# A change to a kernel

A Trainium2 kernel in Tile. Each change is traced through the code before it is run; then its result is given, and at the end why.

## The inputs

From the reference program:

~~~python
D_MODEL = 1024
BATCH = 1
SEQ = 512
DEPTH = 2
CHUNK = 64
Q_BLOCK = 128
ATT_HEADS = 8
ATT_HEAD_DIM = 64
IDX_HEADS = 8
IDX_DIM = 64
TOPK_MAX = 256
ROPE_THETA = 500000.0
ROPE_FRACTION_DIV = 4
GLA_HEADS = 4
GLA_DK = 128
GLA_DV = 256
GLA_GATE_RANK = 16
GLA_TAU = 16.0
D_FF = 2816
CONV_WIDTH = 3
LN_EPS = 1e-5
DN_ALPHA = (2.0 * DEPTH) ** 0.25
DN_BETA = (8.0 * DEPTH) ** -0.25
ATT_WIDTH = ATT_HEADS * ATT_HEAD_DIM
IDXQ_WIDTH = IDX_HEADS * IDX_DIM
GLA_K_WIDTH = GLA_HEADS * GLA_DK
GLA_V_WIDTH = GLA_HEADS * GLA_DV
IN_SPLITS = (ATT_WIDTH, ATT_WIDTH, ATT_WIDTH,
             IDXQ_WIDTH, IDX_DIM, IDX_HEADS,
             GLA_K_WIDTH, GLA_K_WIDTH, GLA_V_WIDTH, GLA_GATE_RANK, GLA_V_WIDTH,
             D_MODEL, D_MODEL)
IN_WIDTH = sum(IN_SPLITS)
kernel_name = "hybrid_dsa_gla_convffn_deepnorm"
F32 = jnp.float32
_drawn_inputs = setup_inputs
def setup_inputs(seed: int = 0) -> dict:
    key = jax.random.key(seed)
    ks = jax.random.split(key, 20)
    L, D = DEPTH, D_MODEL
    nrm = lambda k, shape, s: jax.random.normal(k, shape, F32) * s
    x = jax.random.normal(ks[0], (BATCH, SEQ, D), F32)
    offs = jax.random.randint(ks[1], (BATCH, 1), 0, 64) * CHUNK
    positions = (offs + jnp.arange(SEQ, dtype=jnp.int32)[None, :]).astype(jnp.int32)
    return {
        "x": x,
        "positions": positions,
        "w_in": nrm(ks[2], (L, D, IN_WIDTH), D ** -0.5),
        "gla_w_gate": nrm(ks[3], (L, GLA_GATE_RANK, GLA_K_WIDTH), GLA_GATE_RANK ** -0.5),
        "gla_b_gate": nrm(ks[4], (L, GLA_K_WIDTH), 0.1) + 1.0,
        "gla_norm_g": 1.0 + nrm(ks[5], (L, GLA_V_WIDTH), 0.02),
        "p_attn": nrm(ks[6], (L, ATT_WIDTH, D), ATT_WIDTH ** -0.5),
        "p_gla": nrm(ks[7], (L, GLA_V_WIDTH, D), GLA_V_WIDTH ** -0.5),
        "w_mix_out": nrm(ks[8], (L, D, D), DN_BETA * D ** -0.5),
        "b_mix_out": nrm(ks[9], (L, D), 0.02),
        "ln1_g": 1.0 + nrm(ks[10], (L, D), 0.02),
        "ln1_b": nrm(ks[11], (L, D), 0.02),
        "w_up": nrm(ks[12], (L, D, 2 * D_FF), D ** -0.5),
        "conv_w": nrm(ks[13], (L, CONV_WIDTH, 2 * D_FF), CONV_WIDTH ** -0.5),
        "conv_b": nrm(ks[14], (L, 2 * D_FF), 0.02),
        "w_down": nrm(ks[15], (L, D_FF, D), DN_BETA * D_FF ** -0.5),
        "ln2_g": 1.0 + nrm(ks[16], (L, D), 0.02),
        "ln2_b": nrm(ks[17], (L, D), 0.02),
    }
def setup_inputs(seed=0):
    import zlib
    import numpy as np
    out = dict(_drawn_inputs(seed))
    spreads = {}
    factors = {'gla_w_gate': 3.309, 'gla_b_gate': 6.229, 'gla_norm_g': 8.0, 'conv_b': 5.879}
    for name, (base, spread) in spreads.items():
        noise = np.random.default_rng([zlib.crc32(name.encode()), seed]).standard_normal(out[name].shape)
        drawn = base * np.exp(spread * noise) if base else spread * noise
        out[name] = __import__('jax').numpy.asarray(drawn.astype(out[name].dtype))
    for name, factor in factors.items():
        out[name] = (out[name] * factor).astype(out[name].dtype)
    return out
~~~

## The kernel

This version passes the check below. Parts that the changes do not touch are left out, as marked.

~~~python
import math
from contextlib import ExitStack
import numpy as np
import concourse.bass as bass
import concourse.bacc as bacc
import concourse.tile as tile
from concourse import mybir
from concourse.masks import make_identity
F32 = mybir.dt.float32
F32R = mybir.dt.float32r
I32 = mybir.dt.int32
AF = mybir.ActivationFunctionType
ALU = mybir.AluOpType
PSUM = bass.MemoryType.PSUM
DRAM = bass.MemoryType.DRAM
D, S, L = 1024, 512, 2
KT = D // 128
TB = S // 128
HEADS, HD = 8, 64
GH, DK, DV = 4, 128, 256
RANK = 16
FF = 2816
NF = FF // 128
TOPK = 128
EPS = 1e-5
ALPHA = (2.0 * L) ** 0.25
IK0 = 32
NSM = IK0 + 64 + 8
THETA = 500000.0
NEG = -1e30
OUT_OF_REACH = -1e38
TAKEN = -3e38
TM_CHUNKS = ["iq", "gk", "gv0", "gv1", "aq", "ak", "av"]
COL = {"aq": 0, "ak": 512, "av": 1024, "iq": 1536, "ik": 2048, "iw": 2112, "gq": 2120, "gk": 2632,
       "gv0": 3144, "gv1": 3656, "glr": 4168, "gr": 4184, "ga": 5208, "gb": 6232}
FM = {"gq": 0, "gr": 4, "ga": 12, "gb": 20, "pgla": 28, "up": 36}
NFM = 36 + 2 * NF
KA = 14
def two_pi_parts():
    parts, rest = [], 2 * math.pi
    for _ in range(3):
        m, e = math.frexp(rest)
        c = math.floor(m * 4096) / 4096 * 2.0 ** e
        parts.append(c)
        rest -= c
    parts.append(float(np.float32(rest)))
    return parts
class Trunk:
    def __init__(self, ctx, tc, a, out):
        self.tc, self.nc, self.a, self.out = tc, tc.nc, a, out
        pool = lambda n, b, **k: ctx.enter_context(tc.tile_pool(name=n, bufs=b, **k))
        self.cst = pool("cst", 1)
        self.lay = pool("lay", 1)
        self.big = pool("big", 21)
        self.half = pool("half", 6)
        self.tiny = pool("tiny", 6)
        self.wraw = pool("wraw", 3)
        self.wsp = pool("wsp", 5)
        self.acc = pool("acc", 4, space=PSUM)
        self.tps = pool("tps", 2, space=PSUM)
        self.sps = pool("sps", 2, space=PSUM)
        self.dram = pool("dram", 1, space=DRAM)
        self.tasks = []
        self.seq = []
        self.nsp = 0
        self.ready = []
        self.uid = 0
    def name(self, p):
        self.uid += 1
        return f"{p}{self.uid}"
    def u(self, dt=F32R, shape=(128, 2, 512)):
        return self.big.tile(list(shape), dt, name=self.name("u"), tag="u")
    def h(self, tag="h", bufs=None):
        return self.half.tile([128, 512], F32, name=self.name(tag), tag=tag, bufs=bufs)
    def small(self, shape, dt=F32, tag="s", bufs=None):
        return self.tiny.tile(list(shape), dt, name=self.name(tag), tag=tag, bufs=bufs)
    def mid(self):
        return self.lay.tile([128, 2, 256], F32R, name=self.name("mid"), tag="mid", bufs=3)
    def bank(self, pool):
        return pool.tile([128, 512], F32, name=self.name("ps"), tag="ps")
    def spawn(self, gen, rate=1):
        t = [gen, rate, False]
        self.tasks.append(t)
        return t
    def step(self, t):
        try:
            next(t[0])
        except StopIteration:
            t[2] = True
            self.tasks.remove(t)
    def tick(self):
        for t in list(self.tasks):
            for _ in range(t[1]):
                if not t[2]:
                    self.step(t)
    def finish(self, *ts):
        while any(not t[2] for t in ts):
            for t in ts:
                if not t[2]:
                    self.step(t)
    def plan(self, key, src, n=1024):
        self.seq.append((key, src, n))
    def pump(self, ahead, parts=None):
        while self.nsp < len(self.seq) and len(self.ready) < ahead:
            key, src, n = self.seq[self.nsp]
            self.nsp += 1
            raw = self.wraw.tile([128, n], F32, name=self.name("raw"), tag="raw")
            self.nc.sync.dma_start(raw.rearrange(src[1], **src[2]) if src[1] else raw, src[0])
            w = self.wsp.tile([128, 2, n], F32R, name=self.name("w"), tag="w")
            with self.tc.high_priority():
                for c in parts or (slice(0, n),):
                    self.split(w[:, 0, c], w[:, 1, c], raw[:, c])
            self.ready.append((key, w))
    def weight(self, key, keep=0):
        self.pump(4 + keep)
        k, w = self.ready.pop(0)
        assert k == key, (k, key)
        return w
    def split(self, hi, lo, src):
        self.nc.scalar.copy(hi, src)
        self.nc.vector.tensor_sub(lo, src, hi.bitcast(F32))
    def mm3(self, out, lh, ll, rh, rl, start, stop):
        mm = self.nc.tensor.matmul
        mm(out, lh, rl, start=start, stop=False)
        mm(out, ll, rh, start=False, stop=False)
        mm(out, lh, rh, start=False, stop=stop)
    def fm_tile(self, w, tok=(0, S), ps=None):
        if ps is None:
            ps = self.bank(self.acc)
        t0, t1 = tok
        for k in range(KT):
            self.mm3(ps[:, t0:t1], w[:, 0, k * 128:(k + 1) * 128], w[:, 1, k * 128:(k + 1) * 128],
                     self.xT[:, k, 0, t0:t1], self.xT[:, k, 1, t0:t1], k == 0, k == KT - 1)
            if k % 2:
                self.tick()
        return ps
    def tm_chunk(self, l, chunk, evac, pairs=((0, 1, 2, 3),), between=None):
        ws = []
        for pair in pairs:
            if ws and between:
                between()
            ps = [self.bank(self.acc) for _ in pair]
            for g in range(4):
                if len(ws) <= g:
                    ws.append(self.weight((l, chunk, g)))
                w = ws[g].rearrange("p z (k n) -> p z k n", k=2)
                for j, tb in enumerate(pair):
                    for kk in range(2):
                        k = 2 * g + kk
                        c = slice(tb * 128, (tb + 1) * 128)
                        self.mm3(ps[j], self.xT[:, k, 0, c], self.xT[:, k, 1, c], w[:, 0, kk], w[:, 1, kk],
                                 k == 0, k == KT - 1)
                    self.tick()
                    if g == 3:
                        with self.tc.high_priority():
                            evac(tb, ps[j])
    def after(self, prev, fn, *a, **k):
        if prev is None:
            return fn(*a, **k)
        with self.tc.issue_after(getattr(prev, "ins", prev)):
            return fn(*a, **k)
    def constants(self):
        nc = self.nc
        c = self.cst
        self.ident = c.tile([128, 128], F32, name="ident")
# ... lines 166 to 174 left out
        self.tri = c.tile([128, 128], F32R, name="tri")
        nc.vector.tensor_copy(self.tri, trif[:, :128])
        self.ends = c.tile([128, 134], F32R, name="ends")
        nc.vector.tensor_copy(self.ends, trif[:, 128:262])
        self.nhalf = c.tile([128, 16], F32, name="nhalf")
        nc.gpsimd.memset(self.nhalf, -0.5)
        self.bias0 = c.tile([128, 128], F32, name="bias0")
        nc.gpsimd.memset(self.bias0, 0.0)
        nc.gpsimd.memset(self.bias0[0:64, 64:128], NEG)
        self.xT = c.tile([128, KT, 2, S], F32R, name="xT")
    def rope_tables(self):
        nc, c = self.nc, self.cst
        v = nc.vector
        pi_ = c.tile([128, TB], I32, name="posi")
        nc.scalar.dma_start(pi_, self.a["positions"])
        pf = self.small([128, TB, 1], tag="pf", bufs=1)
        v.tensor_copy(pf[:, :, 0], pi_)
        inv = self.small([128, 8], tag="inv", bufs=1)
        for i in range(8):
            v.memset(inv[:, i:i + 1], float(np.float32(THETA ** (-i * 2.0 / 16))))
        sh = [128, TB, 8]
        ang, n, kh, kl, r = (self.h()[:, :TB * 8].rearrange("p (t i) -> p t i", t=TB) for _ in range(5))
        v.tensor_tensor(ang, pf.to_broadcast(sh), inv.unsqueeze(1).to_broadcast(sh), ALU.mult)
        magic = 1.5 * 2.0 ** 23
        v.tensor_scalar(n, ang, 1.0 / (2 * math.pi), magic, op0=ALU.mult, op1=ALU.add)
        v.tensor_scalar(n, n, magic, None, op0=ALU.subtract)
        v.tensor_scalar(kh, n, magic * 512, None, op0=ALU.add)
        v.tensor_scalar(kh, kh, magic * 512, None, op0=ALU.subtract)
        v.tensor_sub(kl, n, kh)
        src = ang
        for p in two_pi_parts():
            v.scalar_tensor_tensor(r, kh, -p, src, op0=ALU.mult, op1=ALU.add)
            v.scalar_tensor_tensor(r, kl, -p, r, op0=ALU.mult, op1=ALU.add)
            src = r
        lim = 3.14159250259
        v.tensor_scalar(r, r, lim, -lim, op0=ALU.min, op1=ALU.max)
        self.cos2 = c.tile([128, TB, 1, 16], F32, name="cos2")
        self.sin2 = c.tile([128, TB, 1, 16], F32, name="sin2")
        nc.scalar.activation(self.sin2[:, :, 0, 8:16], r, AF.Sin)
        nc.scalar.activation(kh, r, AF.Sin, scale=0.5)
        v.tensor_scalar(self.sin2[:, :, 0, 0:8], self.sin2[:, :, 0, 8:16], -1.0, None, op0=ALU.mult)
        v.tensor_mul(kl, kh, kh)
        for j in range(2):
            v.tensor_scalar(self.cos2[:, :, 0, j * 8:j * 8 + 8], kl, -2.0, 1.0, op0=ALU.mult, op1=ALU.add)
    def rope(self, x, tb, heads):
        v = self.nc.vector
        sh = [128, heads, 16]
        cs, sn = self.cos2[:, tb].to_broadcast(sh), self.sin2[:, tb]
        p = self.small([128, HEADS, 16], tag="ra", bufs=1)[:, :heads]
        q = self.small([128, HEADS, 16], tag="rb", bufs=1)[:, :heads]
        v.tensor_mul(p, x[:, :, 0:16], cs)
        half = [128, heads, 8]
        v.tensor_mul(q[:, :, 0:8], x[:, :, 8:16], sn[:, :, 0:8].to_broadcast(half))
        v.tensor_mul(q[:, :, 8:16], x[:, :, 0:8], sn[:, :, 8:16].to_broadcast(half))
        v.tensor_add(x[:, :, 0:16], p, q)
    def layer_consts(self, l):
        nc, a = self.nc, self.a
        raw = self.h()
        nc.gpsimd.memset(raw[:96], 0.0)
        for r in (0, 32, 64):
            nc.scalar.dma_start(raw[r:r + RANK + 1, :], a["w_gate"][l])
        self.wgate = self.h("r", 2).bitcast(F32R)
        nc.scalar.copy(self.wgate[:96], raw[:96])
        nc.vector.tensor_sub(self.wgate[64:96], raw[64:96], self.wgate[64:96].bitcast(F32))
        self.normg = self.lay.tile([128, 8], F32, name=self.name("ng"), tag="ng")
        nc.scalar.dma_start(self.normg, a["norm_g"][l])
        self.convw = self.lay.tile([128, 2 * NF, 3], F32, name=self.name("cw"), tag="cw")
        nc.scalar.dma_start(self.convw, a["conv_w"][l])
        self.convb = self.lay.tile([128, 2 * NF], F32, name=self.name("cb"), tag="cb")
        nc.scalar.dma_start(self.convb, a["conv_b"][l])
    def row(self, name, l):
        t = self.u(F32, (128, 1024))
        self.nc.scalar.dma_start(t, self.a[name][l:l + 1, :].to_broadcast([128, 1024]))
        return t
    def rstd(self, var, n):
        v = self.nc.vector
        ve, r, t = (self.small([128, 16], tag="rs")[:, :n] for _ in range(3))
        v.tensor_scalar(ve, var, EPS, None, op0=ALU.add)
        self.nc.gpsimd.tensor_tensor(r, ve, self.nhalf[:, :n], ALU.pow)
        v.tensor_mul(t, r, r)
        v.tensor_mul(t, t, ve)
        v.tensor_scalar(t, t, -0.5, 1.5, op0=ALU.mult, op1=ALU.add)
        v.tensor_mul(r, r, t)
        return r
    def plan_all(self, l):
        a = self.a
        P = self.plan
        fm = lambda m: P((l, "fm", m), (a["w_fm"][l, m], None))
        small = lambda: P((l, "small"), (a["w_small"][l], None), KT * NSM)
        if l == 0:
            small()
        for g in range(4):
            P((l, "iq", g), (a["w_tm"][l, TM_CHUNKS.index("iq"), g], None))
        if l:
            small()
        for c in self.order:
            if c.startswith("gq"):
                fm(FM["gq"] + int(c[2:]))
            else:
                for g in range(4):
                    P((l, c, g), (a["w_tm"][l, TM_CHUNKS.index(c), g], None))
        for k in range(8):
            fm(FM["gr"] + k)
        for what, m in self.MERGE:
            m = int(m)
            if what == "a":
                if m % 2 == 0:
                    P((l, "pattn", m // 2), (a["p_attn"][l, m // 2], None))
                fm(FM["ga"] + m)
            else:
                fm(FM["pgla"] + m)
                fm(FM["gb"] + m)
        for half in range(2):
            for k in range(KT):
                P((l, "wout", half, k), (a["w_mix_out"][l, k * 128:(k + 1) * 128, :], None))
        for m in range(2 * KA):
            fm(FM["up"] + m)
        for n in range(2):
            for g in range(KA // 2):
                src = a["w_down"][l, g * 256:(g + 1) * 256, n * 512:(n + 1) * 512].rearrange("(k p) n -> p k n", p=128)
                P((l, "wdA", n, g), (src, "p (k n) -> p k n", dict(k=2)))
        for m in range(2 * KA, 2 * NF):
            fm(FM["up"] + m)
        for half in range(2):
            for k in range(KA, NF):
                P((l, "wdB", half, k), (a["w_down"][l, k * 128:(k + 1) * 128, :], None))
    order = ["gk", "gq0", "gq1", "gv0", "gq2", "gq3", "gv1", "aq", "ak", "av"]
    def do_small(self, l):
        nc = self.nc
        w = self.weight((l, "small")).rearrange("p z (k m) -> p z k m", k=KT)
        ps = self.bank(self.acc)
        for k in range(KT):
            self.mm3(ps[:NSM], w[:, 0, k], w[:, 1, k], self.xT[:, k, 0], self.xT[:, k, 1], k == 0, k == KT - 1)
        self.sm = self.h()
        nc.scalar.copy(self.sm[:NSM], ps[:NSM])
        gl = self.u(F32R, (128, 512))
        nc.gpsimd.memset(gl[:96].bitcast(F32), 1.0)
        nc.gpsimd.memset(gl[32:64].bitcast(F32), 0.0)
        nc.scalar.copy(gl[:RANK], ps[:RANK])
        nc.scalar.copy(gl[64:64 + RANK], ps[:RANK])
        nc.vector.tensor_sub(gl[32:32 + RANK], ps[:RANK], gl[:RANK].bitcast(F32))
        self.gl = gl
    def decay_task(self):
        nc = self.nc
        self.dec = self.lay.tile([128, GH, 8], F32, name=self.name("dec"), tag="dec")
        ab, mn = [self.u(F32) for _ in range(2)], [self.u(F32) for _ in range(2)]
        last = None
        act = nc.scalar.activation
        for i in range(2):
            for j in range(2):
                tb = 2 * i + j
                z = self.bank(self.sps)
                nc.tensor.matmul(z, self.gl[:96, tb * 128:(tb + 1) * 128], self.wgate[:96],
                                 start=True, stop=True)
                act(ab[i][:, j], z, AF.Abs)
                nc.vector.tensor_scalar(mn[i][:, j], z, 0.0, None, op0=ALU.min)
                yield
            last = self.after(last, act, ab[i], ab[i], AF.Exp, scale=-1.0)
        for i in range(2):
            last = self.after(last, act, ab[i], ab[i], AF.Ln, bias=1.0)
            nc.vector.tensor_sub(mn[i], mn[i], ab[i])
        yield
        tot = self.bank(self.tps)
        self.expE = [self.u(F32) for _ in range(2)]
        for tb in range(TB):
# ... lines 340 to 351 left out
        ps = self.bank(self.tps)
# ... lines 353 to 358 left out
        ps = self.bank(self.tps)
        for tb in range(TB):
# ... lines 361 to 368 left out
        for tb in range(TB):
# ... lines 370 to 372 left out
        ps = self.bank(self.tps)
        for tb in range(TB):
# ... lines 375 to 378 left out
    def roped(self, dst):
        def evac(tb, ps):
            t = self.h()
            self.nc.scalar.copy(t, ps)
            self.rope(t.rearrange("p (h d) -> p h d", h=HEADS), tb, HEADS)
            dst[tb] = t
        return evac
    def headwise(self, ps):
        t = self.u(F32R, (128, HEADS, 2, 64))
        self.split(t[:, :, 0], t[:, :, 1], ps.rearrange("p (h d) -> p h d", h=HEADS))
        return t.rearrange("p h z d -> p h (z d)")
    def transpose_task(self, src, dst, keep):
        for hp in range(4):
            ps = self.bank(self.tps)
            for tb in range(TB):
                self.nc.tensor.transpose(ps[:, tb * 128:(tb + 1) * 128], src[tb][:, hp * 128:(hp + 1) * 128],
                                         self.ident)
            dst.append(keep(ps))
            yield
    def stack(self, ps):
        t = self.u()
        for j in range(2):
            p, o = slice(64 * j, 64 * j + 64), slice(64 - 64 * j, 128 - 64 * j)
            self.nc.scalar.copy(t[p, j], ps[p])
            self.nc.vector.tensor_sub(t[o, j], ps[p], t[p, j].bitcast(F32))
        return t
    def twice(self, ps):
        t, low = self.u(), self.u()
        for j in range(2):
            p, o = slice(64 * j, 64 * j + 64), slice(64 - 64 * j, 128 - 64 * j)
            self.nc.scalar.copy(t[p, j], ps[p])
            self.nc.scalar.copy(t[o, j], ps[p])
            self.nc.vector.tensor_sub(low[p, j], ps[p], t[p, j].bitcast(F32))
            self.nc.gpsimd.dma_start(low[o, j], low[p, j])
        self.kl.append(low)
        return t
    def mm2(self, out, q, k, kl):
        mm = self.nc.tensor.matmul
        mm(out, q, k, start=True, stop=False)
        mm(out, q, kl, start=False, stop=True)
    def index_task(self, iq, deps):
# ... lines 420 to 426 left out
        for qb in range(TB - 1, 0, -1):
            n = 128 * (qb + 1)
            sc = self.lay.tile([128, n], F32, name=self.name("sc"), tag=f"sc{qb}")
# ... lines 430 to 460 left out
        on = [self.u(F32, (128, 2, 2, DV)) for _ in range(2)]
# ... lines 462 to 494 left out
        prev = None
# ... lines 496 to 509 left out
        for tb in range(TB):
# ... lines 511 to 516 left out
    def softmax_steps(self, h, qT, kT, out):
# ... lines 518 to 521 left out
        for qb in range(TB):
# ... lines 523 to 526 left out
            lg = at[qb]
            mx = self.small([128, 4], tag="mx")
            nc.vector.tensor_tensor_reduce(out=lg, in0=ps[:, :n], in1=self.bias[qb], scale=1.0, scalar=TAKEN,
                                           op0=ALU.add, op1=ALU.max, accum_out=mx[:, 0:1])
            nc.vector.tensor_scalar(mx[:, 1:2], mx[:, 0:1], -(HD ** -0.5), None, op0=ALU.mult)
            nc.scalar.activation(lg, lg, AF.Exp, bias=mx[:, 1:2], scale=HD ** -0.5, accum_out=mx[:, 2:3])
            nc.vector.reciprocal(mx[:, 3:4], mx[:, 2:3])
            nc.vector.tensor_scalar(lg, lg, mx[:, 3:4], None, op0=ALU.mult)
            out.append(lg)
            yield
    def values_steps(self, h, P, V):
        nc = self.nc
        hp, p = h // 2, slice(64 * (h % 2), 64 * (h % 2) + 64)
        if h % 2 == 0:
            self.attnT[hp] = self.u()
        at = self.attnT[hp]
        PT = []
        for sb in range(TB):
            if sb == 0:
                pt = self.u()
            elif sb == 1:
                pt = self.lay.tile([128, 2, 384], F32R, name=self.name("pt"), tag="pt1")
            else:
                pt = self.mid()[:, :, :S - sb * 128]
            ps = self.bank(self.tps)
            for qb in range(sb, TB):
                nc.tensor.transpose(ps[:, qb * 128:(qb + 1) * 128], P[qb][:, sb * 128:(sb + 1) * 128], self.ident)
            self.split(pt[:, 0], pt[:, 1], ps[:, sb * 128:])
            PT.append(pt)
            yield
        ps = self.bank(self.sps)
        mm = nc.tensor.matmul
        for sb in range(TB):
            out, v, last = ps[:, sb * 128:], V[sb][:, h], sb == TB - 1
            if not sb:
                mm(out, v, PT[sb][:, 0], start=True, stop=False)
            mm(out[:64], v[:, :64], PT[sb][:, 1], start=False, stop=False)
            if sb:
                mm(out, v, PT[sb][:, 0], start=False, stop=last)
        low = self.small([128, 512], tag="low", bufs=1)
        nc.scalar.copy(low[:64], ps[64:])
        nc.vector.tensor_add(low[p], ps[:64], low[:64])
        self.split(at[p, 0], at[p, 1], low[p])
        yield
    def attention_task(self, qT, kT, V, deps):
        for d in deps:
            while not d[2]:
                yield
        prev = None
        for h in range(HEADS):
            P = []
            yield from self.softmax_steps(h, qT, kT, P)
            if prev:
                yield from self.values_steps(h - 1, prev, V)
            prev = P
        yield from self.values_steps(HEADS - 1, prev, V)
    def gr_tile(self, l, k):
        if k % 2 == 0:
            self.gr.append(self.u(F32))
        self.nc.scalar.copy(self.gr[k // 2][:, k % 2], self.fm_tile(self.weight((l, "fm", FM["gr"] + k))))
    def gated_task(self):
        nc = self.nc
        for k in range(8):
            g = self.gr[k // 2][:, k % 2]
            sg = self.h()
            nc.scalar.activation(sg, g, AF.Sigmoid)
            nc.vector.scalar_tensor_tensor(sg, g, self.normg[:, k:k + 1], sg, op0=ALU.mult, op1=ALU.mult)
            pt = self.bank(self.tps)
            h, c = k // 2, k % 2
            for tb in range(TB):
# ... lines 597 to 599 left out
            o = self.u()
            self.split(o[:, 0], o[:, 1], sg)
            self.oT.append(o)
            yield
    def merge_a(self, l, m):
        nc = self.nc
        if m % 2 == 0:
            self.wpa = self.weight((l, "pattn", m // 2)).rearrange("p z (m k f) -> p z m k f", m=2, k=4)
        ga = self.fm_tile(self.weight((l, "fm", FM["ga"] + m)))
# ... lines 609 to 623 left out
        gb = self.fm_tile(self.weight((l, "fm", FM["gb"] + m)))
# ... lines 625 to 631 left out
    MERGE = ["a0", "a1", "b0", "a2", "b1", "a3", "b2", "a4", "b3", "a5", "b4", "a6", "b5", "a7", "b6", "b7"]
    def norm(self, tb, g, b, last=False):
        nc = self.nc
        x = self.x[tb]
        bs = self.small([128, 2, 6], tag="bs2")
        for j in range(2):
            nc.vector.bn_stats(bs[:, j], x[:, j * 512:(j + 1) * 512])
        mv = self.small([128, 2], tag="mv2")
        nc.vector.bn_aggr(mv, bs)
        r = self.rstd(mv[:, 1:2], 1)
        for j in range(2):
            c = slice(j * 512, (j + 1) * 512)
            nc.vector.scalar_tensor_tensor(x[:, c], x[:, c], mv[:, 0:1], g[:, c], op0=ALU.subtract, op1=ALU.mult)
            nc.vector.scalar_tensor_tensor(x[:, c], x[:, c], r, b[:, c], op0=ALU.mult, op1=ALU.add)
            if last:
                nc.sync.dma_start(self.out[tb * 128:(tb + 1) * 128, c], x[:, c])
                continue
            ps = self.bank(self.tps)
            for k in range(4):
                nc.tensor.transpose(ps[:, k * 128:(k + 1) * 128], x[:, (4 * j + k) * 128:(4 * j + k + 1) * 128],
                                    self.ident)
            xt = self.xT[:, 4 * j:4 * j + 4, :, tb * 128:(tb + 1) * 128]
            self.split(xt[:, :, 0], xt[:, :, 1], ps.rearrange("p (k t) -> p k t", k=4))
    def mixer(self, l):
# ... lines 656 to 658 left out
        self.kd, self.gv, self.gq, self.on = {}, {0: {}, 1: {}}, {}, {}
# ... lines 660 to 671 left out
                def evac(tb, ps):
                    self.finish(dct)
                    t = self.expE[tb // 2][:, tb % 2]
                    nc.vector.tensor_mul(t, ps, t)
                    self.kd[tb] = self.u()
                    self.split(self.kd[tb][:, 0], self.kd[tb][:, 1], t)
# ... lines 678 to 680 left out
                ps = self.fm_tile(self.weight((l, "fm", FM["gq"] + h)))
# ... lines 682 to 690 left out
                def evac(tb, ps):
                    if c == "av":
                        dst[tb] = self.headwise(ps)
                    else:
                        dst[tb] = self.u()
                        self.split(dst[tb][:, 0], dst[tb][:, 1], ps)
# ... lines 697 to 711 left out
        for what, m in self.MERGE:
            if what + m == "a4":
                bo = self.row("b_mix_out", l)
            if what == "a":
                self.merge_a(l, int(m))
            else:
                self.finish(gated)
                self.merge_b(l, int(m))
        self.x = []
        for tb in range(TB):
            t = self.u(F32, (128, 1024))
            nc.scalar.dma_start(t, self.a["x"][tb * 128:(tb + 1) * 128, :] if l == 0 else self.xs[tb])
            self.x.append(t)
        g, b = self.row("ln1_g", l), self.row("ln1_b", l)
        for tb in range(TB):
            nc.vector.scalar_tensor_tensor(self.x[tb], self.x[tb], ALPHA, bo, op0=ALU.mult, op1=ALU.add)
        self.closing(l, "wout", self.merged, 0, KT, lambda tb: self.norm(tb, g, b))
    def closing(self, l, key, src, k0, k1, norm):
        nc = self.nc
        for half in range(2):
            late = 5 if k0 and l == L - 1 and half else 3
            tbs = (2 * half, 2 * half + 1)
            ps = {(tb, n): self.bank(self.acc) for tb in tbs for n in range(2)}
            ws = {}
            def mm(tb, n, k):
                c, f = slice(tb * 128, (tb + 1) * 128), slice(n * 512, (n + 1) * 512)
                w = ws[k]
                self.mm3(ps[tb, n], src[k][:, 0, c], src[k][:, 1, c], w[:, 0, f], w[:, 1, f], k == k0, k == k1 - 1)
            for k in range(k0, k1 - late):
                ws[k] = self.weight((l, key, half, k))
                for tb in tbs:
                    for n in range(2):
                        mm(tb, n, k)
                self.tick()
            for k in range(k1 - late, k1):
                ws[k] = self.weight((l, key, half, k))
            for tb in tbs:
                for n in range(2):
                    f = slice(n * 512, (n + 1) * 512)
                    for k in range(k1 - late, k1):
                        mm(tb, n, k)
                    nc.vector.tensor_add(self.x[tb][:, f], ps[tb, n], self.x[tb][:, f])
                norm(tb)
    def conv(self, m, ps):
        nc = self.nc
        c = self.h()
        w = self.convw
        nc.scalar.activation(c, ps, AF.Identity, scale=w[:, m, 2:3], bias=self.convb[:, m:m + 1])
        nc.vector.scalar_tensor_tensor(c[:, 1:], ps[:, :S - 1], w[:, m, 1:2], c[:, 1:], op0=ALU.mult, op1=ALU.add)
        nc.vector.scalar_tensor_tensor(c[:, 2:], ps[:, :S - 2], w[:, m, 0:1], c[:, 2:], op0=ALU.mult, op1=ALU.add)
        return c
    def up_pair(self, l, i, pss=None):
        nc = self.nc
        cs = []
        for j in range(2):
            m = 2 * i + j
            ps = pss[j] if pss else self.fm_tile(self.weight((l, "fm", FM["up"] + m)))
            cs.append(self.conv(m, ps))
        a, b = cs
        nc.scalar.activation(a, a, AF.Gelu_apprx_tanh)
        nc.vector.tensor_mul(a, a, b)
        g = self.u()
        self.split(g[:, 0], g[:, 1], a)
        return g
    def ffn(self, l):
        nc = self.nc
        ws = [self.weight((l, "fm", FM["up"] + m)) for m in range(4)]
        pss = [self.bank(self.acc) for _ in range(4)]
        gT = {}
        for tok in ((0, 256), (256, 512)):
            for m in range(4):
                self.fm_tile(ws[m], tok, pss[m])
                if tok[0] and m % 2:
                    gT[m // 2] = self.up_pair(l, m // 2, pss[m - 1:m + 1])
        for i in range(2, KA):
            gT[i] = self.up_pair(l, i)
        for n in range(2):
            ps = [self.bank(self.acc) for _ in range(TB)]
            for g in range(KA // 2):
                w = self.weight((l, "wdA", n, g)).rearrange("p z (k n) -> p z k n", k=2)
                for tb in range(TB):
                    c = slice(tb * 128, (tb + 1) * 128)
                    for kk in range(2):
                        k = 2 * g + kk
                        self.mm3(ps[tb], gT[k][:, 0, c], gT[k][:, 1, c], w[:, 0, kk], w[:, 1, kk], k == 0,
                                 k == KA - 1)
            for tb in range(TB):
                f = slice(n * 512, (n + 1) * 512)
                nc.vector.scalar_tensor_tensor(self.x[tb][:, f], self.x[tb][:, f], ALPHA, ps[tb], op0=ALU.mult,
                                               op1=ALU.add)
        for i in range(KA, NF):
            gT[i] = self.up_pair(l, i)
        g, b = self.row("ln2_g", l), self.row("ln2_b", l)
        self.closing(l, "wdB", gT, KA, NF, lambda tb: self.norm(tb, g, b, last=l == L - 1))
        if l < L - 1:
            self.xs = {}
            for tb in range(TB):
                self.xs[tb] = self.dram.tile([128, D], F32, name=f"xs{tb}")
                nc.scalar.dma_start(self.xs[tb], self.x[tb])
    def run(self):
        warm = self.u()
        self.nc.vector.memset(warm.bitcast(F32), 0.0)
        self.nc.scalar.copy(warm[:, 1, :8], warm[:, 0, :8].bitcast(F32))
        ps = self.bank(self.sps)
        for _ in range(14):
            self.nc.tensor.matmul(ps, warm[:, 0, :128], warm[:, 0], start=True, stop=True)
        self.constants()
        for l in range(L):
            self.plan_all(l)
        raws = [self.u(F32) for _ in range(4)]
        with self.tc.high_priority():
            self.pump(1, [slice(0, NSM), slice(NSM, 4 * NSM), slice(4 * NSM, 8 * NSM)])
            for k in range(KT):
                self.nc.sync.dma_start(raws[k // 2][:, k % 2], self.a["xT"][k])
                self.split(self.xT[:, k, 0], self.xT[:, k, 1], raws[k // 2][:, k % 2])
        self.rope_tables()
        for l in range(L):
            self.layer_consts(l)
            self.mixer(l)
            self.ffn(l)
def layout(i):
    f = lambda n: np.asarray(i[n])
    w = f("w_in")
    cols = lambda n, width: w[:, :, COL[n]:COL[n] + width]
    o = {"x": f("x")[0], "positions": f("positions").reshape(TB, 128).T}
    o["xT"] = f("x")[0].T.reshape(KT, 128, S)
    small = np.concatenate([cols("glr", RANK), cols("ik", IK0 - RANK), cols("ik", 64), cols("iw", HEADS)], axis=2)
    o["w_small"] = small.reshape(L, KT, 128, NSM).transpose(0, 2, 1, 3).reshape(L, 128, KT * NSM)
    tm = np.stack([cols(n, 512) for n in TM_CHUNKS], axis=1)
    o["w_tm"] = tm.reshape(L, 7, 4, 2, 128, 512).transpose(0, 1, 2, 4, 3, 5).reshape(L, 7, 4, 128, 1024)
    tiles = lambda m: m.reshape(L, KT, 128, -1, 128).transpose(0, 3, 2, 1, 4)
    up = f("w_up").reshape(L, D, 2, NF, 128).transpose(0, 1, 3, 2, 4).reshape(L, D, 2 * FF)
    fm = [tiles(m) for m in (cols("gq", 512), cols("gr", 1024), cols("ga", 1024), cols("gb", 1024), f("p_gla"), up)]
    o["w_fm"] = np.concatenate(fm, axis=1).reshape(L, NFM, 128, 1024)
    pa = f("p_attn").reshape(L, 4, 128, 4, 2, 128)
    o["p_attn"] = pa.transpose(0, 3, 2, 4, 1, 5).reshape(L, 4, 128, 1024)
    o["w_gate"] = np.concatenate([f("gla_w_gate"), f("gla_b_gate")[:, None, :]], axis=1)
    o["norm_g"] = f("gla_norm_g").reshape(L, 8, 128).transpose(0, 2, 1)
    o["conv_w"] = f("conv_w").reshape(L, 3, 2, NF, 128).transpose(0, 4, 3, 2, 1).reshape(L, 128, 2 * NF, 3)
# ... lines 851 to 854 left out
def kernel(**inputs):
    from concourse.bass_utils import run_bass_kernel_spmd as _run
    arrays = layout(inputs)
    nc = bacc.Bacc("TRN2", target_bir_lowering=False, num_devices=1)
    a = {k: nc.dram_tensor("in_" + k, v.shape, mybir.dt.from_np(v.dtype), kind="ExternalInput").ap()
         for k, v in arrays.items()}
    out = nc.dram_tensor("out_0", (S, D), F32, kind="ExternalOutput").ap()
    with tile.TileContext(nc) as tc, ExitStack() as ctx:
        Trunk(ctx, tc, a, out).run()
    r = _run(nc, [{"in_" + k: v for k, v in arrays.items()}], core_ids=[0])
    return r.results[0]["out_0"].reshape(1, S, D)
~~~

## The check

Each version is built for the chip and then run in the instruction-level simulator with its race detector on. The run must end, and the outputs must be finite and agree with the reference within bounds. A version can fail by a data race, a semaphore race, a deadlock, NaN or inf, wrong values, a read of memory that it has not written, or a refusal by the build. The simulator fills memory that was never written with NaN and refuses most reads of bytes that still belong to an earlier tile. Tile gives a tile its slot at its first write; tiles of one tag take their slots in the order in which the code first writes them, while other ready work may be reordered; a deadlock over slots is found when the kernel is built. The race detector takes semaphore waits and drains, with what follows from them, as order. Queue order serves between TensorE's matmuls and transposes, except in the row-tile case below; on another engine it does not order a compute instruction's write after an earlier compute instruction's read, whatever the distance. It also counts as data races, when nothing orders them, two engines on one PSUM bank and 32-partition quadrant, reads included; two matmuls from different row tiles of one tiling mode into one bank and quadrant; and two Pool instructions in which different Q7 cores both read or both write the same 16 partitions, the cores being counted from each operand's start partition. A wait on an engine's compute instruction covers its earlier compute instructions. Most reads of SBUF or PSUM bytes last written under another tensor's name are refused, padding included.

## Change 1, to the kernel above

~~~diff
--- before.py
+++ after.py
@@ -35,7 +35,8 @@
        "gv0": 3144, "gv1": 3656, "glr": 4168, "gr": 4184, "ga": 5208, "gb": 6232}
 FM = {"gq": 0, "gr": 4, "ga": 12, "gb": 20, "pgla": 28, "up": 36}
 NFM = 36 + 2 * NF
-KA = 14
+DIRECT = 2
+PHASES = [6, 12, 16]
 def two_pi_parts():
     parts, rest = [], 2 * math.pi
     for _ in range(3):
@@ -54,7 +55,7 @@
         self.big = pool("big", 21)
         self.half = pool("half", 6)
         self.tiny = pool("tiny", 6)
-        self.wraw = pool("wraw", 3)
+        self.wraw = pool("wraw", 2)
         self.wsp = pool("wsp", 5)
         self.acc = pool("acc", 4, space=PSUM)
         self.tps = pool("tps", 2, space=PSUM)
@@ -64,6 +65,7 @@
         self.seq = []
         self.nsp = 0
         self.ready = []
+        self.spare = None
         self.uid = 0
     def name(self, p):
         self.uid += 1
@@ -100,30 +102,62 @@
                     self.step(t)
     def plan(self, key, src, n=1024):
         self.seq.append((key, src, n))
+    def raw(self, n):
+        if self.spare is None:
+            t = self.wraw.tile([128, 2, 1024], F32, name=self.name("raw"), tag="raw")
+            self.spare = t[:, 1]
+            return t[:, 0, :n]
+        t, self.spare = self.spare, None
+        return t[:, :n]
     def pump(self, ahead, parts=None):
-        while self.nsp < len(self.seq) and len(self.ready) < ahead:
+        while self.nsp < len(self.seq) and sum(c for _, _, c in self.ready) < ahead:
             key, src, n = self.seq[self.nsp]
             self.nsp += 1
-            raw = self.wraw.tile([128, n], F32, name=self.name("raw"), tag="raw")
+            if n == "pair":
+                self.ready.append((key, self.pair_weights(src), 3))
+                continue
+            raw = self.raw(n)
             self.nc.sync.dma_start(raw.rearrange(src[1], **src[2]) if src[1] else raw, src[0])
             w = self.wsp.tile([128, 2, n], F32R, name=self.name("w"), tag="w")
             with self.tc.high_priority():
                 for c in parts or (slice(0, n),):
                     self.split(w[:, 0, c], w[:, 1, c], raw[:, c])
-            self.ready.append((key, w))
+            self.ready.append((key, w, 1))
     def weight(self, key, keep=0):
         self.pump(4 + keep)
-        k, w = self.ready.pop(0)
+        k, w, _ = self.ready.pop(0)
         assert k == key, (k, key)
         return w
+    def pair_weights(self, src):
+        nc = self.nc
+        self.spare = None
+        raw = self.wraw.tile([128, 2, 1024], F32, name=self.name("raw"), tag="raw")
+        nc.sync.dma_start(raw, src)
+        b11, b21, b12, b22 = (raw[:, f, h * 512:(h + 1) * 512] for f in range(2) for h in range(2))
+        t, r = self.u(F32), self.u(F32)
+        one = self.u()
+        w = [self.wsp.tile([128, 2, 2, 512], F32R, name=self.name("w"), tag="w") for _ in range(3)]
+        with self.tc.high_priority():
+            add = nc.gpsimd.tensor_add
+            add(t[:, 0], b11, b12)
+            add(t[:, 1], t[:, 0], b22)
+            add(r[:, 0], t[:, 1], b21)
+            add(r[:, 1], b12, b22)
+            self.split(one[:, 0], one[:, 1], b11)
+            self.split(w[0][:, 0], w[0][:, 1], t)
+            self.split(w[1][:, 0], w[1][:, 1], r)
+            self.split(w[2][:, 0], w[2][:, 1], raw[:, :, 512:])
+        two = lambda x, j: (x[:, 0, j], x[:, 1, j])
+        return {"b11": (one[:, 0], one[:, 1]), "t1": two(w[0], 0), "t2": two(w[0], 1), "t4": two(w[1], 0),
+                "t3": two(w[1], 1), "b21": two(w[2], 0), "b22": two(w[2], 1)}
     def split(self, hi, lo, src):
         self.nc.scalar.copy(hi, src)
         self.nc.vector.tensor_sub(lo, src, hi.bitcast(F32))
-    def mm3(self, out, lh, ll, rh, rl, start, stop):
+    def mm3(self, out, lh, ll, rh, rl, start, stop, **kw):
         mm = self.nc.tensor.matmul
-        mm(out, lh, rl, start=start, stop=False)
-        mm(out, ll, rh, start=False, stop=False)
-        mm(out, lh, rh, start=False, stop=stop)
+        mm(out, lh, rl, start=start, stop=False, **kw)
+        mm(out, ll, rh, start=False, stop=False, **kw)
+        mm(out, lh, rh, start=False, stop=stop, **kw)
     def fm_tile(self, w, tok=(0, S), ps=None):
         if ps is None:
             ps = self.bank(self.acc)
@@ -220,8 +254,8 @@
         v = self.nc.vector
         sh = [128, heads, 16]
         cs, sn = self.cos2[:, tb].to_broadcast(sh), self.sin2[:, tb]
-        p = self.small([128, HEADS, 16], tag="ra", bufs=1)[:, :heads]
-        q = self.small([128, HEADS, 16], tag="rb", bufs=1)[:, :heads]
+        pq = self.h().rearrange("p (z h d) -> p z h d", z=4, h=HEADS)
+        p, q = pq[:, 0, :heads], pq[:, 1, :heads]
         v.tensor_mul(p, x[:, :, 0:16], cs)
         half = [128, heads, 8]
         v.tensor_mul(q[:, :, 0:8], x[:, :, 8:16], sn[:, :, 0:8].to_broadcast(half))
@@ -287,16 +321,21 @@
         for half in range(2):
             for k in range(KT):
                 P((l, "wout", half, k), (a["w_mix_out"][l, k * 128:(k + 1) * 128, :], None))
-        for m in range(2 * KA):
-            fm(FM["up"] + m)
-        for n in range(2):
-            for g in range(KA // 2):
-                src = a["w_down"][l, g * 256:(g + 1) * 256, n * 512:(n + 1) * 512].rearrange("(k p) n -> p k n", p=128)
-                P((l, "wdA", n, g), (src, "p (k n) -> p k n", dict(k=2)))
-        for m in range(2 * KA, 2 * NF):
-            fm(FM["up"] + m)
+        for i in range(NF):
+            m = FM["up"] + 2 * i
+            if i < DIRECT:
+                fm(m)
+                fm(m + 1)
+            else:
+                P((l, "pair", i), a["w_fm"][l, m:m + 2].rearrange("m p c -> p m c"), "pair")
+            if i + 1 in PHASES:
+                k0 = max([0] + [k for k in PHASES if k <= i])
+                for n in range(2):
+                    for g in range(k0 // 2, (i + 1) // 2):
+                        src = a["w_down"][l, g * 256:(g + 1) * 256, n * 512:(n + 1) * 512]
+                        P((l, "wdA", n, g), (src.rearrange("(k p) n -> p k n", p=128), "p (k n) -> p k n", dict(k=2)))
         for half in range(2):
-            for k in range(KA, NF):
+            for k in range(PHASES[-1], NF):
                 P((l, "wdB", half, k), (a["w_down"][l, k * 128:(k + 1) * 128, :], None))
     order = ["gk", "gq0", "gq1", "gv0", "gq2", "gq3", "gv1", "aq", "ak", "av"]
     def do_small(self, l):
@@ -563,7 +602,7 @@
             mm(out[:64], v[:, :64], PT[sb][:, 1], start=False, stop=False)
             if sb:
                 mm(out, v, PT[sb][:, 0], start=False, stop=last)
-        low = self.small([128, 512], tag="low", bufs=1)
+        low = self.h()
         nc.scalar.copy(low[:64], ps[64:])
         nc.vector.tensor_add(low[p], ps[:64], low[:64])
         self.split(at[p, 0], at[p, 1], low[p])
@@ -752,62 +791,148 @@
                         mm(tb, n, k)
                     nc.vector.tensor_add(self.x[tb][:, f], ps[tb, n], self.x[tb][:, f])
                 norm(tb)
-    def conv(self, m, ps):
+    def conv(self, m, ps, also=None):
         nc = self.nc
         c = self.h()
         w = self.convw
         nc.scalar.activation(c, ps, AF.Identity, scale=w[:, m, 2:3], bias=self.convb[:, m:m + 1])
         nc.vector.scalar_tensor_tensor(c[:, 1:], ps[:, :S - 1], w[:, m, 1:2], c[:, 1:], op0=ALU.mult, op1=ALU.add)
-        nc.vector.scalar_tensor_tensor(c[:, 2:], ps[:, :S - 2], w[:, m, 0:1], c[:, 2:], op0=ALU.mult, op1=ALU.add)
+        if also:
+            nc.scalar.activation(ps, ps, AF.Copy, scale=w[:, m, 0:1])
+            also.tensor_add(c[:, 2:], ps[:, :S - 2], c[:, 2:])
+        else:
+            nc.vector.scalar_tensor_tensor(c[:, 2:], ps[:, :S - 2], w[:, m, 0:1], c[:, 2:], op0=ALU.mult,
+                                           op1=ALU.add)
         return c
-    def up_pair(self, l, i, pss=None):
-        nc = self.nc
-        cs = []
-        for j in range(2):
-            m = 2 * i + j
-            ps = pss[j] if pss else self.fm_tile(self.weight((l, "fm", FM["up"] + m)))
-            cs.append(self.conv(m, ps))
-        a, b = cs
+    def gate(self, i, pss, also=None):
+        nc = self.nc
+        a, b = (self.conv(2 * i + j, pss[j], also) for j in range(2))
         nc.scalar.activation(a, a, AF.Gelu_apprx_tanh)
         nc.vector.tensor_mul(a, a, b)
         g = self.u()
-        self.split(g[:, 0], g[:, 1], a)
+        nc.scalar.copy(g[:, 0], a)
+        (also or nc.vector).tensor_sub(g[:, 1], a, g[:, 0].bitcast(F32))
         return g
+    def factors(self):
+        nc = self.nc
+        xt = self.xT
+        full = lambda: self.u(F32, (128, 4, 256))
+        blk = lambda t, k: xt[:, 4 * k:4 * k + 4, :, 256 * t:256 * t + 256]
+        def whole(eng, t, k):
+            f, x = full(), blk(t, k).bitcast(F32)
+            eng.tensor_add(f, x[:, :, 0], x[:, :, 1])
+            return f
+        def halves(f):
+            out = [self.u(F32R, (128, 2, 2, 256)) for _ in range(2)]
+            for j in range(2):
+                self.split(out[j][:, :, 0], out[j][:, :, 1], f[:, 2 * j:2 * j + 2])
+            return lambda k, z: out[k // 2][:, k % 2, z]
+        X = {}
+        pick = lambda t, k: lambda kt, z: xt[:, 4 * k + kt, z, 256 * t:256 * t + 256]
+        X["11"], X["12"], X["22"], X["b"] = pick(0, 0), pick(0, 1), pick(1, 1), pick(1, 0)
+        f21 = whole(nc.vector, 1, 0)
+        xb = whole(nc.gpsimd, 0, 0)
+        nc.vector.tensor_sub(xb, f21, xb)
+        f22 = whole(nc.gpsimd, 1, 1)
+        nc.vector.tensor_sub(f21, f22, f21)
+        X["c"] = halves(f21)
+        nc.vector.tensor_sub(f22, f22, xb)
+        X["a"] = halves(f22)
+        f12 = whole(nc.gpsimd, 0, 1)
+        nc.vector.tensor_sub(f12, f22, f12)
+        X["d"] = halves(f12)
+        return X, xb
+    def pair_steps(self, l, i, X, out):
+        nc = self.nc
+        w = self.weight((l, "pair", i))
+        pools = [self.acc] * 4 if i % 2 else [self.tps, self.tps, self.sps, self.sps]
+        al, be, ep, ga = (self.bank(p)[:, :256] for p in pools)
+        lo, hi = slice(0, 256), slice(256, 512)
+        ew = self.mid().bitcast(F32)
+        E, W = ew[:, 0], ew[:, 1]
+        ua, ub = self.h(), self.h()
+        def product(ps, wk, xk, start):
+            wh, wl = w[wk]
+            for k in range(4):
+                c = slice(k * 128, (k + 1) * 128)
+                self.mm3(ps, wh[:, c], wl[:, c], X[xk](k, 0), X[xk](k, 1), start and k == 0, k == 3,
+                         skip_group_check=True)
+        sub = nc.vector.tensor_sub
+        product(al, "b11", "11", True)
+        yield
+        with self.tc.high_priority():
+            nc.scalar.copy(E, al)
+        product(be, "t2", "a", True)
+        with self.tc.high_priority():
+            sub(ub[:, lo], be, E)
+        product(ep, "t1", "c", True)
+        product(ga, "t4", "22", True)
+        product(be, "t3", "b", False)
+        with self.tc.high_priority():
+            sub(W, be, E)
+            sub(ub[:, hi], W, ep)
+            sub(ua[:, hi], ga, W)
+        product(al, "b21", "12", False)
+        with self.tc.high_priority():
+            nc.scalar.copy(ua[:, lo], al)
+        yield
+        product(ep, "b22", "d", False)
+        with self.tc.high_priority():
+            sub(ub[:, lo], ub[:, lo], ep)
+        out[i] = self.gate(i, (ua, ub), nc.gpsimd)
     def ffn(self, l):
         nc = self.nc
-        ws = [self.weight((l, "fm", FM["up"] + m)) for m in range(4)]
-        pss = [self.bank(self.acc) for _ in range(4)]
+        ws = [self.weight((l, "fm", FM["up"] + m)) for m in range(2 * DIRECT)]
+        pss = [self.bank(self.acc) for _ in range(2 * DIRECT)]
         gT = {}
+        X, xb = self.factors()
         for tok in ((0, 256), (256, 512)):
-            for m in range(4):
+            for m in range(2 * DIRECT):
                 self.fm_tile(ws[m], tok, pss[m])
                 if tok[0] and m % 2:
-                    gT[m // 2] = self.up_pair(l, m // 2, pss[m - 1:m + 1])
-        for i in range(2, KA):
-            gT[i] = self.up_pair(l, i)
+                    gT[m // 2] = self.gate(m // 2, pss[m - 1:m + 1])
+        self.split(self.xT[:, 0:4, 0, 256:], self.xT[:, 0:4, 1, 256:], xb)
+        prev = None
+        for i in range(DIRECT, NF):
+            cur = self.pair_steps(l, i, X, gT)
+            next(cur)
+            if prev:
+                for _ in prev:
+                    pass
+            next(cur)
+            prev = cur
+            if i + 1 in PHASES or i == NF - 1:
+                for _ in prev:
+                    pass
+                prev = None
+            if i + 1 in PHASES:
+                self.down(l, gT, max([0] + [k for k in PHASES if k <= i]), i + 1)
+        g, b = self.row("ln2_g", l), self.row("ln2_b", l)
+        self.closing(l, "wdB", gT, PHASES[-1], NF, lambda tb: self.norm(tb, g, b, last=l == L - 1))
+        if l < L - 1:
+            self.xs = {}
+            for tb in range(TB):
+                self.xs[tb] = self.dram.tile([128, D], F32, name=f"xs{tb}")
+                nc.scalar.dma_start(self.xs[tb], self.x[tb])
+    def down(self, l, gT, k0, k1):
+        nc = self.nc
         for n in range(2):
             ps = [self.bank(self.acc) for _ in range(TB)]
-            for g in range(KA // 2):
+            for g in range(k0 // 2, k1 // 2):
                 w = self.weight((l, "wdA", n, g)).rearrange("p z (k n) -> p z k n", k=2)
                 for tb in range(TB):
                     c = slice(tb * 128, (tb + 1) * 128)
                     for kk in range(2):
                         k = 2 * g + kk
-                        self.mm3(ps[tb], gT[k][:, 0, c], gT[k][:, 1, c], w[:, 0, kk], w[:, 1, kk], k == 0,
-                                 k == KA - 1)
+                        self.mm3(ps[tb], gT[k][:, 0, c], gT[k][:, 1, c], w[:, 0, kk], w[:, 1, kk], k == k0,
+                                 k == k1 - 1)
             for tb in range(TB):
                 f = slice(n * 512, (n + 1) * 512)
-                nc.vector.scalar_tensor_tensor(self.x[tb][:, f], self.x[tb][:, f], ALPHA, ps[tb], op0=ALU.mult,
-                                               op1=ALU.add)
-        for i in range(KA, NF):
-            gT[i] = self.up_pair(l, i)
-        g, b = self.row("ln2_g", l), self.row("ln2_b", l)
-        self.closing(l, "wdB", gT, KA, NF, lambda tb: self.norm(tb, g, b, last=l == L - 1))
-        if l < L - 1:
-            self.xs = {}
-            for tb in range(TB):
-                self.xs[tb] = self.dram.tile([128, D], F32, name=f"xs{tb}")
-                nc.scalar.dma_start(self.xs[tb], self.x[tb])
+                if k0:
+                    nc.vector.tensor_add(self.x[tb][:, f], ps[tb], self.x[tb][:, f])
+                else:
+                    nc.vector.scalar_tensor_tensor(self.x[tb][:, f], self.x[tb][:, f], ALPHA, ps[tb], op0=ALU.mult,
+                                                   op1=ALU.add)
     def run(self):
         warm = self.u()
         self.nc.vector.memset(warm.bitcast(F32), 0.0)
~~~

### Trace

**Step 1. The hunks.**
- `KA` is replaced by `DIRECT = 2` and `PHASES = [6, 12, 16]`.
- `wraw` goes from 3 to 2 buffers. `raw()` gives halves of a [128, 2, 1024] tile, and `spare` keeps the second half.
- `pump` counts weights by `sum(c ...)`. Entries are triples, and a pair counts 3.
- `pair_weights` is new: one raw tile, three "u" tiles `t`, `r`, `one`, three "w" tiles, and Pool adds.
- `mm3` passes keywords on.
- `rope` and `values_steps` take scratch from tag "h" instead of tags "ra", "rb" and "low".
- `plan_all` orders pairs and `wdA` by phase.
- `conv` gets `also`, and `gate` replaces `up_pair`.
- `factors` and `pair_steps` form a seven-product scheme on 256-token halves. `ffn` rewrites part of `xT`, and `down` is split out.

**Step 2. Does `raw()` hand out the right bytes?** The first call takes `t[:, 0, :n]` and the second takes `t[:, :n]` of `spare`. The small weight has n = 8 × 104 = 832, under 1024. A half is written by its own DMA before its own split, under one tile's name. `pair_weights` sets `spare` to None, so an unused half is never read. A raw tile is held until its second half is split. That split needs a "w" slot that only earlier "w" tiles hold, so no circle forms here.

**Step 3. Is the plan order the order of use?** The plan has fm 0..3 and pairs 2..5. Then comes `wdA` with g 0..2 for both n, pairs 6..11, g 3..5, pairs 12..15, g 6..7, pairs 16..21, and `wdB` with k 16..21. In `ffn`, i = 5, 11 and 15 drain `prev` and call `down` with (0, 6), (6, 12), (12, 16). `closing` starts at 16. The keys agree. For the last layer, `late = 5` leaves k = 16 alone in the first loop and holds five weights, which are exactly five slots.

**Step 4. Do the "w" slots lock?** With fm 0..3 held, `weight` for m = 1 sees a sum of 3 and pumps pair 2, whose first "w" takes slot five. The other two follow when the direct tiles release theirs, which needs nothing of pair 2. At pair i, lookahead pumps pair i+1. Pair i-1's `w[2]`, the three of pair i and one of i+1 fill five slots. The next needs `w[2]` of i-1, freed by `product(ep, "b22", "d", False)`. That product needs no later weight. The order closes.

**Step 5. Do the 21 "u" slots lock?** `factors` at most holds four `x`, three of pair 2, and `f21, xb, f22, f12` with six halves: 17. After it the steady part is four `x` and six halves, 10. At i = 4: 10, plus `g0..g3`, plus `one` of 4, plus three of pair 5, gives 18. At `down` with six `gT` and pair 6 pumped: 19. Pair 7's three would exceed 21 until some of pair 6's `t`, `r` or the `gT` go. `down` itself takes no "u", so they do go. At the end, 10 + 6 + two rows is 18. No circle shows.

**Step 6. Is the algebra right?** `raw[:, f, h*512:...]` runs f outer, h inner, so the names b11, b21, b12, b22 match feature tile and K half. `t` = (b11+b12, b11+b12+b22), `r` = (sum of all four, b12+b22). In `factors`: xb = A21−A11, c = A22−A21, a = A11+A22−A21, d = a−A12. The in-place order is safe, since `xb` is formed from `f21` before `f21` changes.
- W = a·t2 + xb·t3 − A11·b11 = b11(A22−A21) + (b12+b22)A22.
- `ub[hi]` = W − c·t1 = A21·b12 + A22·b22.
- `ua[hi]` = A22·t4 − W = A21·b11 + A22·b21.
- `ub[lo]` = a·t2 − A11·b11 − c·t1 − d·b22 = A11·b12 + A12·b22.
- `ua[lo]` = A11·b11 + A12·b21.

All four blocks are correct. The sums cost a few fp32 roundings; hi/lo splits are kept for every factor.

**Step 7. Is `xT` overwritten too early?** `self.split(self.xT[:, 0:4, 0, 256:], ...)` comes after both token passes of the direct tiles and after `factors`' reads, in traced order, so the tile tracking makes it wait. `X["b"]` reads it later. Pick "11", "12" and "22" lie in other blocks. In layer 0 the next `norm` calls write all of `xT` again.

**Step 8. PSUM.** Each of al, be, ep, ga has its own bank and uses 256 columns. `be` starts with t2 and later adds t3 with `start=False`. The Trainium skill's PSUM page says that bits stay set until the next first-matmul clear there, so the second group adds. `E` is copied from `al` before `b21` is traced; the scalar read and the later TensorE write are ordered by tile dependencies. Even pairs use `tps`/`sps`, odd pairs `acc`, so the overlap of pair i+1's `al` with pair i's `ep` lies in different pools. Pairs 5, 11, 15 and 21 finish before `down` or `closing` takes `acc`.

**Step 9. Are the new operands legal?** The Pool's operands in `pair_weights`, `factors` and `gate` are SBUF. In `conv` with `also`, `ps` is `ua` or `ub`, SBUF; the direct tiles pass no `also`, so the Pool never meets PSUM. All these new Pool operands start at partition 0, so in them each Q7 core stays in its own partitions. `AF.Copy` with a [128, 1] scale is in-place on `ua`, after the Vector read of `ps[:, :S - 1]`, which is tracked. The Trainium skill's ScalarE page allows a pointer scale. A Pool write to F32R in `g[:, 1]` is new; the Trainium skill does not say that it is refused.

**Step 10. Does "h" lock?** A pair uses `ub`, `ua`, then two `c`: at most four or so of six live across two pairs, in code order. In `roped`, four kept tiles, one scratch and `sm` make six. For `ak`, the tiles of `aq` go as their transposes finish, and those wait for no later "h" tile in the printed lines. `mixer`, `index_task` and `gated_task` are partly left out, so other holders are not visible.

**Step 11. SBUF space.** `wraw` grows from 12 to 16 KiB. Tags "ra", "rb" and "low" return 512 + 512 + 2048 bytes. Net growth is 1024 bytes. The total cannot be formed with tags left out, and the visible ones already come to about 206 KiB, so a small risk stays. `mid` reuses its three slots for `E` and `W`, with the same shape.

**Step 12. Weighing.** No printed line leads to a failure. The riskiest new access is the overwrite of `xT`'s block (1, 0) while direct tiles read it; it is closed by the split being traced after both token passes. What remains open is "h" slots in hidden tasks, about 1 KiB of space, and rounding before layer 1's index choice. The forecast is a pass.

Verdict before the run: it passes the check (chance of passing: 70 in 100).

### Result

The version passed the check. It also gave the right result on a Trainium2 chip.

## Why change 1 passed

A near version was refused by the build:

~~~text
ValueError: I-5081: Engine Pool is invalid for TensorScalarPtr instruction. Must be DVE. A scalar_tensor_tensor runs only on the Vector engine (DVE), and the compiler refuses the program. Use nc.vector.scalar_tensor_tensor
  line 877, in pair_steps: out[i] = self.gate(i, (ua, ub), nc.gpsimd)
  line 805, in gate: a, b = (self.conv(2 * i + j, pss[j], also) for j in range(2))
  line 805, in <genexpr>: a, b = (self.conv(2 * i + j, pss[j], also) for j in range(2))
  line 800, in conv: (also or nc.vector).scalar_tensor_tensor(c[:, 2:], ps[:, :S - 2], w[:, m, 0:1], c[:, 2:], op0=ALU.mult,
~~~

From that version to this one (the hunks that bear on the fault; 5 others are left out):

~~~diff
--- before.py
+++ after.py
@@ -798,6 +798,10 @@
         nc.scalar.activation(c, ps, AF.Identity, scale=w[:, m, 2:3], bias=self.convb[:, m:m + 1])
         nc.vector.scalar_tensor_tensor(c[:, 1:], ps[:, :S - 1], w[:, m, 1:2], c[:, 1:], op0=ALU.mult, op1=ALU.add)
-        (also or nc.vector).scalar_tensor_tensor(c[:, 2:], ps[:, :S - 2], w[:, m, 0:1], c[:, 2:], op0=ALU.mult,
-                                                 op1=ALU.add)
+        if also:
+            nc.scalar.activation(ps, ps, AF.Copy, scale=w[:, m, 0:1])
+            also.tensor_add(c[:, 2:], ps[:, :S - 2], c[:, 2:])
+        else:
+            nc.vector.scalar_tensor_tensor(c[:, 2:], ps[:, :S - 2], w[:, m, 0:1], c[:, 2:], op0=ALU.mult,
+                                           op1=ALU.add)
         return c
     def gate(self, i, pss, also=None):
~~~

The place most open to breaking is the call `self.gate(i, (ua, ub), nc.gpsimd)`, which hands the Pool to `conv` as `also`. The last tap multiplies by a per-partition weight `w[:, m, 0:1]` and adds to `c`. In the near version `(also or nc.vector).scalar_tensor_tensor(...)` put that fused form on the Pool, and the build refused it: "Engine Pool is invalid for TensorScalarPtr instruction. Must be DVE". The rule comes from the message.

Here the multiplication is on ScalarE, `nc.scalar.activation(ps, ps, AF.Copy, scale=w[:, m, 0:1])`, and for this tap the Pool gets only `also.tensor_add(c[:, 2:], ps[:, :S - 2], c[:, 2:])`, two SBUF tensors and no pointer scalar. Overwriting `ps` is harmless: the earlier taps read it first in the code, and each of `ua` and `ub` is used by one `conv` only. The fused form stays in the `else` branch on `nc.vector`, for the direct tiles, whose `ps` is PSUM. The passing kernel had the same fused line, always on `nc.vector`.

Five other hunks of the near diff are not printed. The near message names none of their lines, so whether any of them was needed is not shown.

The trace in hindsight. The forecast was right. Step 9 came nearest: it placed `also` on SBUF operands only and accepted the ScalarE pointer scale, but checked memory and partitions, not that the fused form with a pointer scalar is barred from the Pool.

Step 10 is false: "at most four or so of six live across two pairs". One pair's `ua`, `ub` and two `c` can still be live when the next pair's `ub` and `ua` are first written, so the code allows six of six. Its order of use still lets slots free. Two steps are too broad. In step 3, `late = 5` holds only in the second half of the last layer. In step 4, the lookahead at pairs 5, 11 and 15 pumps a `wdA` weight and at pair 21 a `wdB` weight, not a next pair.

The result settles the doubts about the `F32R` Pool write, space, "h" slots and rounding for this version. Step 10's view of hidden holders and step 11's total rested on left-out lines.

To carry over. When a helper's elementwise step is moved to the Pool, check each instruction form it issues: a `scalar_tensor_tensor` must stay on VectorE, whereas a plain `tensor_add` on SBUF operands was accepted here.
